# A change to a kernel

A Trainium2 kernel in Tile. Each change is traced through the code before it is run; then its result is given, and at the end why.

## The inputs

From the reference program:

~~~python
D_MODEL = 1024
BATCH = 1
SEQ = 256
DEPTH = 2
MEM_LEN = 256
HEAD_DIM = 64
N_SB_HEADS = 8
N_FOX_HEADS = 8
N_MEM_HEADS = 4
MEM_HEAD_DIM = 128
SB_W = N_SB_HEADS * HEAD_DIM
FOX_W = N_FOX_HEADS * HEAD_DIM
MEM_W = N_MEM_HEADS * MEM_HEAD_DIM
N_BRANCH = 3
IN_W = 3 * SB_W + 3 * FOX_W + N_FOX_HEADS + MEM_W
D_FF = ((8 * D_MODEL // 3 + 127) // 128) * 128
Q_BLOCK = 128
RMS_EPS = 1e-6
N_A_LAYERS = DEPTH // 2
N_B_LAYERS = DEPTH - N_A_LAYERS
CONV_WIDTH = 3
D_FF_2 = 2816
N_HEADS = 8
QK_NOPE_DIM = 128
QK_ROPE_DIM = 64
V_HEAD_DIM = 128
Q_LORA_RANK = 512
KV_LORA_RANK = 256
ROPE_THETA = 10000.0
_drawn_inputs = setup_inputs
def setup_inputs(seed=0):
    out = dict(first_inputs(seed))
    for name, value in second_inputs(seed + 1).items():
        if name != "x":
            out[name + "_2"] = value
    return out
def setup_inputs(seed=0):
    import zlib
    import numpy as np
    out = dict(_drawn_inputs(seed))
    spreads = {}
    factors = {'mem_norm_g': 4.584,
     'b_gate': 5.597,
     'a_mix_norm_2': 3.342,
     'b_mix_norm_2': 8.0,
     'b_q_norm_2': 8.0,
     'kv_in_norm_2': 8.0,
     'kv_norm_2': 8.0,
     'ffn_norm_2': 5.321,
     'final_norm_2': 2.793}
    for name, (base, spread) in spreads.items():
        noise = np.random.default_rng([zlib.crc32(name.encode()), seed]).standard_normal(out[name].shape)
        drawn = base * np.exp(spread * noise) if base else spread * noise
        out[name] = __import__('jax').numpy.asarray(drawn.astype(out[name].dtype))
    for name, factor in factors.items():
        out[name] = (out[name] * factor).astype(out[name].dtype)
    return out
~~~

## The kernel

This version passes the check below. Parts that the changes do not touch are left out, as marked.

~~~python
import math
from contextlib import ExitStack
import numpy as np
import concourse.bass as bass
import concourse.tile as tile
from concourse import mybir
F32 = mybir.dt.float32
F32R = mybir.dt.float32r
AF = mybir.ActivationFunctionType
ALU = mybir.AluOpType
AX = mybir.AxisListType
PSUM = bass.MemoryType.PSUM
DRAM = bass.MemoryType.DRAM
P = 128
D = 1024
S = 256
NT = 2
KD = D // P
DFF = 2816
KF = DFF // P
DEPTH = 2
EPS = 1e-6
NEG = -1.0e30
def _by_k(w):
    return w.reshape(w.shape[0] // P, P, w.shape[1])
def _by_col(w):
    k, n = w.shape[0] // P, w.shape[1] // P
    return w.reshape(k, P, n, P).transpose(2, 1, 0, 3).reshape(n, P, k * P)
def _side_by_side(parts):
    return _by_k(np.concatenate(parts, axis=1))
def _woven(parts):
    return np.stack([_by_col(p) for p in parts], axis=1).reshape(-1, P, parts[0].shape[0])
def _pairs(a):
    n, p, w = a.shape
    return a.reshape(n // 2, 2, p, w).transpose(0, 2, 1, 3).reshape(n // 2, p, 2 * w)
def _head_cols(w, first, width, stride, n):
    return w.reshape(w.shape[0], n, stride)[:, :, first:first + width].reshape(w.shape[0], n * width)
def _halves(w):
    return w.reshape(-1, 2, 4, 64).transpose(0, 2, 1, 3).reshape(w.shape)
def _w_in(I, l):
    w = I["w_in"][l]
    o = np.cumsum([0, 512, 512, 512, 512, 512, 512, 8, 512])
    p = {n: w[:, o[i]:o[i + 1]] for i, n in enumerate(["qs", "ks", "vs", "qf", "kf", "vf", "f", "qm"])}
    return {n: _halves(a) if n in ("qs", "ks", "qf", "kf") else a for n, a in p.items()}
def _br(I, l, name):
    return _pairs(_by_col(I[name][l]))
def _pad_cols(w, n):
    out = np.zeros((w.shape[0], n), w.dtype)
    out[:, :w.shape[1]] = w
    return out
def _three(w):
    a = _by_k(w)
    a = np.concatenate([a, np.zeros((1,) + a.shape[1:], a.dtype)])
    return a.reshape(3, 3, P, -1).transpose(0, 2, 1, 3).reshape(3, P, -1)
def _gains(I):
    rows = []
    for l in range(DEPTH):
        rows += [I["ffn1_pre_g"][l], I["ffn1_post_g"][l], I["mix_pre_g"][l], I["mix_post_g"][l],
                 I["ffn2_pre_g"][l], I["ffn2_post_g"][l]]
    rows += [I["mem_norm_g"], I["a_mix_norm_2"][0], I["ffn_norm_2"][0], I["kv_in_norm_2"],
             I["b_mix_norm_2"][0], I["ffn_norm_2"][1], I["final_norm_2"]]
    rows.append(np.concatenate([I["b_q_norm_2"][0], I["kv_norm_2"], np.zeros(256, np.float32)]))
    return np.stack(rows)
GAIN = {n: i for i, n in enumerate(
    [f"{n}{l}" for l in range(DEPTH) for n in ("ffn1_pre", "ffn1_post", "mix_pre", "mix_post", "ffn2_pre", "ffn2_post")]
    + ["mem", "a_mix", "ffnA", "kv_in", "b_mix", "ffnB", "final", "small"])}
def _per_partition(I):
    cols = []
    for l in range(DEPTH):
        cols.append(I["b_gate"][l].reshape(24, P).T)
    cols.append(I["a_conv_2"][0].reshape(3, 8, P).transpose(2, 1, 0).reshape(P, 24))
    for l in range(DEPTH):
        cols.append(I["ffn_conv_2"][l].reshape(3, 44, P).transpose(2, 1, 0).reshape(P, 132))
    bf = np.zeros((P, DEPTH), np.float32)
    bf[:8] = I["b_forget"].T
    cols.append(bf)
    return np.ascontiguousarray(np.concatenate(cols, axis=1))
PP_BGATE, PP_ACONV, PP_FCONV, PP_BF, PP_N = 0, 48, 72, 336, 338
def _consts():
    i = np.arange(P)
    after = (i[:, None] > i[None, :])
    strict = (i[:, None] < i[None, :])
    cmask = np.where(i[None, :] <= i[:, None], 0.0, NEG)
    inv = (1.0 / (np.float32(10000.0) ** (np.arange(0, 64, 2, dtype=np.float32) / np.float32(64)))).astype(np.float32)
    ang = np.arange(S, dtype=np.float32)[:, None] * inv[None, :]
    cos, sin = np.cos(ang).astype(np.float32), np.sin(ang).astype(np.float32)
    tok = lambda a: a.reshape(NT, P, 32).transpose(1, 0, 2).reshape(P, 64)
    ones = np.ones((P, P))
    return np.concatenate([after, ones, strict, cmask, tok(cos), tok(sin)], axis=1).astype(np.float32)
C_AFTER, C_ONES, C_STRICT, C_CMASK, C_COS, C_SIN, C_N = 0, 128, 256, 384, 512, 576, 640
class Act:
    def __init__(self, prog, nk):
        n = -(-nk // 4)
        self.hi = [prog.t4(F32R, "acth") for _ in range(n)]
        self.lo = [prog.t4(F32R, "actl") for _ in range(n)]
    def h(self, k, ts=slice(0, S)):
        return self.hi[k // 4][:, k % 4, ts]
    def l(self, k, ts=slice(0, S)):
        return self.lo[k // 4][:, k % 4, ts]
    def part(self, k, n, t):
        ts = slice(t * P, t * P + P)
        return [x[k // 4][:, k % 4:k % 4 + n, ts] for x in (self.hi, self.lo)]
    def blocks(self, k, n):
        return [x[k // 4][:, k % 4:k % 4 + n] for x in (self.hi, self.lo)]
class Task:
    def __init__(self, gen, due):
        self.gen, self.due, self.alive = gen, due, True
class Program:
    NW = 8
    NB4 = 18
    NB2 = 13
    NR = 5
    NG = 3
    FINE = 3
    DELAY = dict(across=5000, first=4000, pT=3000, sb_half=16000, sb_z=3500, sb_ln=4500, sb_cum=2000, sb_w=3000,
                 sb_o=2600, decay=8000, fox_gap=4000, att_o=1000, fox_p=7000, mem_gap=4000, mem_p=6500, mem_norm=20000,
                 conv0=3000, conv_gap=3000, cf_gap=3000, kv=6000, q=4000, rope=4500, lat_gap=3500, lat_o=500,
                 lat_p=5000, n_conv=4000, n_ffnA=4000, n_q=4000, n_mla=4000, n_ffn1=11000, n_mix=6500, n_ffn2=6500)
    TAIL = 6
    HEAD = 6
    HEAD0 = 2
    WARM = 9
    def __init__(self, nc, tc, ctx, stop=None):
        self.nc, self.tc, self.stop = nc, tc, stop
        self.sources = {}
        pool = lambda name, **kw: ctx.enter_context(tc.tile_pool(name=name, bufs=1, **kw))
        self.cp, self.wp, self.ap_, self.sp = pool("const"), pool("w"), pool("act"), pool("work")
        self.pm, self.pz, self.pt = [pool(n, space=PSUM) for n in ("pmm", "pz", "ptr")]
        self.dp = pool("dram", space=DRAM)
        self.now, self.tasks, self.inside = 0.0, [], False
    def spawn(self, gen, delay=0):
        t = Task(gen, self.now + delay)
        self.tasks.append(t)
        self.pump()
        return t
    def step(self, t):
        self.inside = True
        try:
            t.due = max(self.now, t.due) + next(t.gen)
        except StopIteration:
            t.alive = False
            self.tasks.remove(t)
        self.inside = False
    def pump(self):
        while not self.inside:
            due = [t for t in self.tasks if t.due <= self.now]
            if not due:
                return
            self.step(min(due, key=lambda t: t.due))
    def tick(self, ns):
        self.now += ns
        self.pump()
    def join(self, *tasks):
        assert not self.inside
        for t in tasks:
            while t is not None and t.alive:
                n = min(self.tasks, key=lambda t: t.due)
                self.now = max(self.now, n.due)
                self.step(n)
    def following(self, task, gen):
        yield from self.wait(task)
        yield from gen
    def wait(self, *tasks):
        while any(t.alive for t in tasks):
            yield 400
    def t4(self, dt=F32, name="t4", shape=(4, S)):
        return self.ap_.tile([P] + list(shape), dt, tag="t4", bufs=self.NB4, name=name)
    def t2(self, dt=F32, name="t2", shape=(512,)):
        return self.sp.tile([P] + list(shape), dt, tag="t2", bufs=self.NB2, name=name)
    def col(self, n, name):
        return self.sp.tile([P, n], F32, tag="col", bufs=16, name=name)
    def mm_bank(self, name="mm"):
        return self.pm.tile([P, 512], F32, tag="mm", bufs=4, name=name)
    def z_bank(self):
        return self.pz.tile([P, 512], F32, tag="z", bufs=2, name="z")
    def tr_bank(self):
        return self.pt.tile([P, 512], F32, tag="tr", bufs=2, name="tr")
    def dram(self, name, shape, fn):
        self.sources[name] = fn
        return self.nc.dram_tensor(name, tuple(shape), F32, kind="ExternalInput").ap()
    def weights(self, name, n, w, fn):
        return self.dram(name, (n, P, w), fn)
    def take(self, src, i):
        nc, w = self.nc, src.shape[2]
        raw = self.wp.tile([P, 1024], F32, tag="raw", bufs=self.NR, name="raw")
        hi = self.wp.tile([P, 1024], F32R, tag="hi", bufs=self.NW, name="hi")
        lo = self.wp.tile([P, 1024], F32R, tag="lo", bufs=self.NW, name="lo")
        nc.sync.dma_start(out=raw[:, :w], in_=src[i])
        nc.scalar.copy(out=hi[:, :w], in_=raw[:, :w])
        nc.vector.tensor_tensor(out=lo[:, :w], in0=raw[:, :w], in1=hi[:, :w].bitcast(F32), op=ALU.subtract)
        return hi, lo
    def gain(self, name, half=False):
        g = self.sp.tile([P, D], F32, tag="gain", bufs=self.NG, name="gain")
        self.nc.sync.dma_start(out=g, in_=self.gains[GAIN[name]].partition_broadcast(P))
        if half:
            self.nc.gpsimd.tensor_scalar(out=g, in0=g, scalar1=0.5, scalar2=1.0, op0=ALU.mult, op1=ALU.mult)
        return g
    def mm_a(self, outs, x, k, t, hi, lo, first, last):
        nc = self.nc
        ts = slice(t * P, t * P + P)
        for ps, cs in outs:
            nc.tensor.matmul(ps, x.h(k, ts), hi[:, cs], start=first, stop=False)
            nc.tensor.matmul(ps, x.h(k, ts), lo[:, cs], start=False, stop=False)
        for ps, cs in outs:
            nc.tensor.matmul(ps, x.l(k, ts), hi[:, cs], start=False, stop=last)
        self.tick(sum(3 * ps.shape[1] / 2.4 for ps, _ in outs))
    def mm_b(self, ps, x, hi, lo, nk, base=0):
        nc = self.nc
        for k in range(nk):
            c = slice(base + k * P, base + k * P + P)
            nc.tensor.matmul(ps, hi[:, c], x.h(k), start=k == 0, stop=False)
            nc.tensor.matmul(ps, hi[:, c], x.l(k), start=False, stop=False)
            nc.tensor.matmul(ps, lo[:, c], x.h(k), start=False, stop=k == nk - 1)
            self.tick(3 * S / 2.4)
    def cols_b(self, src, blocks, x, nk, per, evac):
        ps = chunk = None
        for b in blocks:
            if b % per == 0:
                chunk = self.take(src, b // per)
            if b % 2 == 0:
                ps = self.mm_bank().rearrange("p (a q) -> p a q", q=S)
            self.mm_b(ps[:, b % 2], x, *chunk, nk, base=(b % per) * nk * P)
            if b % 2:
                evac(b - 1, ps)
    def rows_a(self, chunks, outs, x, done, head=0, tail=0, ready=(None, None)):
        nk = len(chunks)
        held = []
        ready = list(ready)
        def run(t, part):
            self.join(ready[t])
            for k, c in part:
                self.mm_a(outs[t], x, k, t, *c, first=k == 0, last=k == nk - 1)
        for k in range(nk):
            held.append((k, chunks[k]()))
            if k < head:
# ... lines 236 to 249 left out
        for t in range(NT):
# ... lines 251 to 255 left out
            done(t)
    def whole(self, src, nk, per=1):
        kept = {}
        def one(k):
            if k % per == 0:
                kept[0] = self.take(src, k // per)
            w = src.shape[2] // per
            return [c[:, (k % per) * w:(k % per) * w + w] for c in kept[0]]
        return [lambda k=k: one(k) for k in range(nk)]
    def banks(self, n, w=512):
        ps = [[self.mm_bank(f"acc{t}{a}")[:, :w] for a in range(n)] for t in range(NT)]
        return ps, [[(p, slice(w * a, w * a + w)) for a, p in enumerate(ps[t])] for t in range(NT)]
    def split(self, dst, src, lo_engine=None):
        self.nc.scalar.copy(out=dst[0], in_=src)
        (lo_engine or self.nc.vector).tensor_tensor(out=dst[1], in0=src, in1=dst[0].bitcast(F32), op=ALU.subtract)
    def transposed(self, *parts):
        ps, w = self.tr_bank(), 0
        for n in parts:
            for c in range(n.shape[1] // P):
                self.nc.tensor.transpose(ps[:, w * P:w * P + P], n[:, c * P:c * P + P], self.ident)
                w += 1
        self.tick(w * 107)
        return ps[:, :w * P].rearrange("p (c q) -> p c q", q=P)
    def transpose_split(self, n, dst):
        self.split(dst, self.transposed(n))
    def rstd(self, sums):
        nc = self.nc
        v, r = self.col(1, "v"), self.col(1, "r")
        if len(sums) == 2:
            nc.vector.tensor_scalar(out=v, in0=sums[0], scalar1=sums[1], scalar2=EPS, op0=ALU.add, op1=ALU.add)
        else:
            nc.vector.tensor_scalar(out=v, in0=sums[0], scalar1=EPS, scalar2=None, op0=ALU.add)
        nc.gpsimd.tensor_tensor(out=r, in0=v, in1=self.mhalf, op=ALU.pow)
        return r
    def mean_sq(self, src, scale):
        junk = self.sp.tile([P, 512], F32, tag="junk", bufs=1, name="junk")
        ss = self.col(1, "ss")
        self.nc.scalar.activation(out=junk[:, :src.shape[1]], in_=src, func=AF.Square, scale=scale, accum_out=ss)
        return ss
    def row_rstd(self, h):
        return self.rstd([self.mean_sq(h[:, a * 512:a * 512 + 512], 1.0 / math.sqrt(D)) for a in range(2)])
    def nrm(self, w=512):
        return self.sp.tile([P, 512], F32, tag="nrm", bufs=3, name="nrm")[:, :w]
    def scaled(self, src, r, g):
        n = self.nrm(src.shape[1])
        self.nc.vector.scalar_tensor_tensor(out=n, in0=src, scalar=r, in1=g, op0=ALU.mult, op1=ALU.mult)
        return n
    def pre_gain(self, t, g, x, r, delay):
        h = self.h[t]
        ns = []
        for a in range(2):
            cs = slice(a * 512, a * 512 + 512)
            ns.append(self.nrm())
            self.nc.vector.tensor_tensor(out=ns[a], in0=h[:, cs], in1=g[:, cs], op=ALU.mult)
        yield delay
        for a in range(2):
            self.transpose_split(ns[a], x.part(4 * a, 4, t))
        if r is not None:
            self.nc.gpsimd.tensor_copy(out=r[:, t:t + 1], in_=self.row_rstd(h))
    def pre_norm(self, t, g, x, delay, h=None):
        h = self.h[t] if h is None else h
        r = self.row_rstd(h)
        ns = [self.scaled(h[:, a * 512:a * 512 + 512], r, g[:, a * 512:a * 512 + 512]) for a in range(2)]
        yield delay
        for a in range(2):
            self.transpose_split(ns[a], x.part(4 * a, 4, t))
    def residual(self, t, ps, post):
        nc, h = self.nc, self.h[t]
        if post is not None:
            r = self.rstd([self.mean_sq(p, 1.0 / math.sqrt(D)) for p in ps])
        for a in range(2):
            cs = slice(a * 512, a * 512 + 512)
            if post is None:
                nc.vector.tensor_tensor(out=h[:, cs], in0=ps[a], in1=h[:, cs], op=ALU.add)
                continue
            y = self.sp.tile([P, 512], F32, tag="y", bufs=2, name="y")
            nc.vector.scalar_tensor_tensor(out=y, in0=ps[a], scalar=r, in1=post[:, cs], op0=ALU.mult, op1=ALU.mult)
            nc.vector.tensor_tensor(out=h[:, cs], in0=h[:, cs], in1=y, op=ALU.add)
    def row_scales(self):
        return self.sp.tile([P, NT], F32, tag="rows", bufs=2, name="rows")
    def across(self, r, ready):
        rb = self.sp.tile([P, S], F32, tag="rb", bufs=1, name="rb")
        def make():
# ... lines 339 to 341 left out
            for t in range(NT):
                d = self.sp.tile([P, P], F32, tag="diag", bufs=2, name="diag")
                nc.vector.tensor_scalar(out=d, in0=self.ident, scalar1=r[:, t:t + 1], scalar2=None, op0=ALU.mult)
                ds.append(d)
            yield self.DELAY["across"]
            ps = self.tr_bank()
            for t in range(NT):
                nc.tensor.matmul(ps[:, t * P:t * P + P], self.ones32, ds[t], start=True, stop=True)
            nc.vector.tensor_copy(out=rb, in_=ps[:, :S])
        return rb, self.spawn(make())
    def both(self, rb):
        return rb.unsqueeze(1).broadcast_to((P, 2, S))
    def out_proj(self, src, nk, x, post, nxt, tail=None, before={}):
        ps, outs = self.banks(2)
        tasks = []
        tail = self.TAIL if tail is None else tail
        def then(t):
            self.residual(t, ps[t], post)
            yield from nxt(t)
        chunks = self.whole(src, nk)
        def chunk(k):
            self.join(*before.get(k, ()))
            return chunks[k]()
        self.rows_a([lambda k=k: chunk(k) for k in range(nk)], outs, x, lambda t: tasks.append(self.spawn(then(t))), tail=tail)
        return tasks
    def ffn(self, name, gw, uw, dw, l, x, r, ready, mid, nxt, early=None):
        nc = self.nc
        head = self.weights(f"{name}_gu0", KD, 1024, lambda I: _side_by_side([I[gw][l][:, :512], I[uw][l][:, :512]]))
        src = self.weights(f"{name}_gu", 36, 1024, lambda I: _woven([I[gw][l][:, 512:], I[uw][l][:, 512:]]))
        dsrc = self.weights(f"{name}_dn", KF, D, lambda I: _by_k(I[dw][l]))
        hT = Act(self, KF)
        ps, outs = self.banks(2)
        def first(t):
            sg, a = self.t2(name="sg"), self.t2(name="ga")
            nc.scalar.activation(out=sg, in_=ps[t][0], func=AF.Silu, scale=r[:, t:t + 1])
            nc.vector.scalar_tensor_tensor(out=a, in0=ps[t][1], scalar=r[:, t:t + 1], in1=sg, op0=ALU.mult, op1=ALU.mult)
            yield self.DELAY["first"]
            self.transpose_split(a, hT.part(0, 4, t))
        rb, made = self.across(r, ready)
        self.rows_a(self.whole(head, KD), outs, x, lambda t: self.spawn(first(t)), head=early or self.HEAD, ready=ready)
        rb = self.both(rb)
        self.join(made)
        for c in range(4, KF):
            bank = self.mm_bank("gu").rearrange("p (a q) -> p a q", q=S)
            for i in range(2):
                self.mm_b(bank[:, i], x, *self.take(src, 2 * (c - 4) + i), KD)
            y = self.t2(name="gy", shape=(2, S))
            nc.vector.tensor_tensor(out=y, in0=bank, in1=rb, op=ALU.mult)
            nc.scalar.activation(out=y[:, 0], in_=y[:, 0], func=AF.Silu)
            nc.gpsimd.tensor_tensor(out=y[:, 0], in0=y[:, 0], in1=y[:, 1], op=ALU.mult)
            self.split([d[:, 0] for d in hT.blocks(c, 1)], y[:, 0], nc.gpsimd)
        return self.out_proj(dsrc, KF, hT, mid(), nxt)
    def softmax(self, z, nh, nk, scale):
        nc = self.nc
        m, sums = self.col(nh, "m"), self.col(nh, "sums")
        p = self.t2(name="p", shape=(nh, nk))
        nc.vector.tensor_reduce(out=m, in_=z, axis=AX.X, op=ALU.max, negate=True)
        if scale != 1.0:
            nc.vector.tensor_scalar(out=m, in0=m, scalar1=scale, scalar2=None, op0=ALU.mult)
        for i in range(nh):
            self.last_exp = nc.scalar.activation(out=p[:, i], in_=z[:, i], func=AF.Exp, bias=m[:, i:i + 1], scale=scale,
                                                 accum_out=sums[:, i:i + 1])
        return p, sums
    def weighted(self, p, sums, nh, nk, v, d, o):
        nc = self.nc
        pT = self.t2(name="pT", shape=(nh, nk // P, P))
        nc.scalar.copy(out=pT.rearrange("p h a q -> p (h a) q"), in_=self.transposed(p.rearrange("p h k -> p (h k)")))
        yield self.DELAY["pT"]
        ps = self.tr_bank()
        for i in range(nh):
            for a in range(nk // P):
# ... lines 413 to 418 left out
    def keep_before(self, x, engine):
        x = x.rearrange("p (j q) -> p j q", q=P)
        engine.tensor_tensor(out=x, in0=x, in1=self.strict.unsqueeze(1).broadcast_to((P, 4, P)), op=ALU.mult)
    def stick_breaking(self, q, k, v, x):
        tasks = []
        for e in range(2):
            tasks.append(self.spawn(self.stick_breaking_half(e, q, k, v, x)))
            yield self.DELAY["sb_half"]
        yield from self.wait(*tasks)
    def stick_breaking_half(self, e, q, k, v, x):
        nc = self.nc
        rows = slice(64 * e, 64 * e + 64)
        units = []
        for a, b in ((1, 1), (0, 1), (0, 0)):
            z = self.z_bank()
            for j in range(4):
                nc.tensor.matmul(z[:, j * P:j * P + P], k[rows, j, a * P:a * P + P], q[rows, j, b * P:b * P + P],
# ... lines 436 to 438 left out
            nc.scalar.activation(out=lb, in_=z, func=AF.Abs)
            nc.scalar.activation(out=lb, in_=lb, func=AF.Exp, scale=-1.0)
            nc.scalar.activation(out=lb, in_=lb, func=AF.Ln, bias=1.0)
            nc.vector.scalar_tensor_tensor(out=lb, in0=z, scalar=0.0, in1=lb, op0=ALU.min, op1=ALU.subtract)
            nc.vector.tensor_tensor(out=ln, in0=lb, in1=z, op=ALU.subtract)
            if a == b:
                self.keep_before(ln, nc.vector)
            hl = [self.t2(F32R, name=f"ln{n}") for n in "hl"]
            self.split(hl, ln, nc.gpsimd)
            units.append((a, b, lb, hl))
            yield self.DELAY["sb_z"]
        yield self.DELAY["sb_ln"]
        w, keep = {}, None
        for a, b, lb, hl in units:
            cum = self.tr_bank()
            nc.tensor.matmul(cum, self.after, hl[0], start=True, stop=False)
            nc.tensor.matmul(cum, self.after, hl[1], start=False, stop=a == b)
# ... lines 456 to 462 left out
            if a == b:
                self.keep_before(lb, nc.gpsimd)
            w[a, b] = lb
            yield self.DELAY["sb_cum"]
        yield self.DELAY["sb_w"]
        o = []
        for b in range(NT):
            ps = self.tr_bank()
            for j in range(4):
                for a in range(b + 1):
# ... lines 473 to 480 left out
    def decay(self, f, bias, got):
# ... lines 482 to 484 left out
        nc.scalar.activation(out=sp, in_=f, func=AF.Abs, bias=b8)
        nc.scalar.activation(out=sp, in_=sp, func=AF.Exp, scale=-1.0)
        nc.scalar.activation(out=sp, in_=sp, func=AF.Ln, bias=1.0)
        nc.vector.tensor_scalar(out=m, in0=f, scalar1=b8, scalar2=0.0, op0=ALU.add, op1=ALU.min)
        nc.vector.tensor_tensor_scan(out=c, data0=m, data1=sp, initial=0.0, op0=ALU.add, op1=ALU.subtract)
        cd = self.dp.tile([8, S], F32, tag="cd", bufs=2, name="cd")
        nc.sync.dma_start(out=cd, in_=c)
# ... lines 492 to 495 left out
        cq = self.sp.tile([P, NT, 8], F32, tag="cq", bufs=1, name="cq")
        tr = self.tr_bank()
        for t in range(NT):
            nc.tensor.transpose(tr[:, t * 8:t * 8 + 8], c[:, t * P:t * P + P], self.ident[:8, :8])
# ... lines 500 to 502 left out
        for i in range(2):
            nc.gpsimd.tensor_tensor(out=c0[:, 4 * i:4 * i + 4], in0=ck[i][:, :, :P], in1=cm, op=ALU.subtract)
            nc.gpsimd.tensor_tensor(out=ck[i][:, :, P:], in0=ck[i][:, :, P:], in1=cm, op=ALU.subtract)
        got += [cq, ck, c0]
    def forgetting(self, q, k, v, decay, x, before):
        yield from self.wait(*before)
        o = [self.t2(name="o", shape=(8, 64)) for _ in range(NT)]
        for t in range(NT):
            nh = 4 // (t + 1)
            tasks = []
            for e in range(2):
                for j0 in range(0, 4, nh):
                    tasks.append(self.spawn(self.forgetting_unit(t, e, j0, nh, q, k, v, decay, o[t])))
                    yield self.DELAY["fox_gap"]
            yield from self.wait(*tasks)
            yield self.DELAY["att_o"]
            self.transpose_split(o[t].rearrange("p h d -> p (h d)"), x.part(0, 4, t))
    def forgetting_unit(self, t, e, j0, nh, q, k, v, decay, o):
        nc = self.nc
        cq, ck, c0 = decay
        n = (t + 1) * P
        rows = slice(64 * e, 64 * e + 64)
        z = self.z_bank().rearrange("p (h k) -> p h k", k=n)
        for i in range(nh):
            nc.tensor.matmul(z[:, i], q[rows, j0 + i, t * P:t * P + P], k[rows, j0 + i, :n], start=True, stop=True)
        self.tick(860)
        h0 = 4 * e + j0
        for i in range(nh):
            h = h0 + i
            key = c0[:, h] if t == 0 else ck[h // 4][:, h % 4]
            nc.vector.scalar_tensor_tensor(out=z[:, i], in0=z[:, i], scalar=cq[:, t, h:h + 1], in1=key,
                                           op0=ALU.add, op1=ALU.subtract)
        p, sums = self.softmax(z, nh, n, 1.0)
        yield self.DELAY["fox_p"]
        yield from self.weighted(p, sums, nh, n, lambda a, i: v[:, a, (h0 + i) * 64:(h0 + i) * 64 + 64], 64, o[:, h0:h0 + nh])
    def memory_attention(self, q, k, v, x, before):
        yield from self.wait(*before)
        o = [self.t2(name="o", shape=(4, P)) for _ in range(NT)]
        for t in range(NT):
            tasks = []
            for h0 in range(0, 4, 2):
                tasks.append(self.spawn(self.memory_unit(t, h0, q, k, v, o[t])))
                yield self.DELAY["mem_gap"]
            yield from self.wait(*tasks)
            yield self.DELAY["att_o"]
            self.transpose_split(o[t].rearrange("p h d -> p (h d)"), x.part(0, 4, t))
    def memory_unit(self, t, h0, q, k, v, o):
        nc = self.nc
        z = self.z_bank().rearrange("p (h k) -> p h k", k=S)
        for i in range(2):
            nc.tensor.matmul(z[:, i], q[:, h0 + i, t * P:t * P + P], k[:, h0 + i], start=True, stop=True)
        self.tick(860)
        p, sums = self.softmax(z, 2, S, P ** -0.5)
        yield self.DELAY["mem_p"]
        yield from self.weighted(p, sums, 2, S, lambda a, i: v[:, a, (h0 + i) * P:(h0 + i) * P + P], P, o[:, h0:h0 + 2])
    def to_sbuf(self, dst, scale=None):
        def evac(b, ps):
            if scale is None:
                self.nc.vector.tensor_copy(out=dst[:, b:b + 2], in_=ps)
            else:
                self.nc.scalar.mul(out=dst[:, b:b + 2], in_=ps, mul=scale)
        return evac
    def memory_norm(self):
        x, g = Act(self, KD), self.gain("mem")
        def one(t):
            m = self.t4(name="memrow", shape=(D,))
            self.nc.sync.dma_start(out=m, in_=self.mem[t * P:t * P + P, :])
            yield from self.pre_norm(t, g, x, self.DELAY["mem_norm"], h=m)
        return x, [self.spawn(one(t)) for t in range(NT)]
    def memory_kv(self, l, x, ready):
        nc = self.nc
        ksrc = self.weights(f"mem_k{l}", 4, 1024, lambda I: _by_col(I["w_mem_kv"][l][:, :512]))
        vsrc = self.weights(f"mem_v{l}", 4, 1024, lambda I: _pairs(_by_k(I["w_mem_kv"][l][:, 512:])))
        k = self.t4(name="mem_k")
        v = self.t4(name="mem_v", shape=(NT, 512))
        self.join(*ready)
        self.cols_b(ksrc, range(4), x, KD, 1, self.to_sbuf(k))
        ps, outs = self.banks(1)
        self.rows_a(self.whole(vsrc, KD, 2), outs, x, lambda t: nc.scalar.copy(out=v[:, t], in_=ps[t][0]))
        return k, v
    def mixer(self, l, x, ready, mem, post, nxt):
# ... lines 584 to 593 left out
        def done(t):
            nc.scalar.copy(out=vs[:, t], in_=ps[t][0])
            nc.vector.tensor_copy(out=vf[:, t], in_=ps[t][1])
        self.rows_a(self.whole(src_v, KD), outs, x, done, ready=ready, tail=2)
        def proj(n, scale=None):
            dst = self.t4(name=n)
            self.cols_b(part(n), range(4), x, KD, 1, self.to_sbuf(dst, scale))
            return dst
        self.tc.keep_in_program_order(nc.scalar.preload_act_table_set("natural_log_exp_and_others"))
        f = self.mm_bank("f")
        self.mm_b(f[:, :S], x, *self.take(src_f, 0), KD)
        decay = []
        td = self.spawn(self.decay(f[:8, :S], PP_BF + l, decay))
        o = [Act(self, 4) for _ in range(3)]
        qs, ks = proj("qs", 0.125), proj("ks")
        tasks = [self.spawn(self.stick_breaking(qs, ks, vs, o[0]))]
        qf, kf = proj("qf", 0.125), proj("kf")
        tasks.append(self.spawn(self.forgetting(qf, kf, vf, decay, o[1], [td, tasks[0]])))
        qm = proj("qm")
        tasks.append(self.spawn(self.memory_attention(qm, mk, mv, o[2], [tasks[1]])))
        gates = [self.t4(name="gate") for _ in range(6)]
        def bias(b, ps):
            for i in range(2):
                j = b + i
                c = PP_BGATE + 24 * l + j
                nc.vector.tensor_scalar(out=gates[j // 4][:, j % 4], in0=ps[:, i], scalar1=self.pp[:, c:c + 1], scalar2=None, op0=ALU.add)
        self.cols_b(src_g, range(24), x, KD, 1, bias)
        self.join(*tasks)
        with self.tc.issue_after(self.last_exp.ins):
            for g in gates:
                nc.scalar.activation(out=g, in_=g, func=AF.Sigmoid)
        merged = Act(self, KD)
        for b in range(0, KD, 2):
            parts = []
            for i in range(3):
                chunk = self.take(src_br[i], b // 2)
                ps = self.mm_bank("br").rearrange("p (a q) -> p a q", q=S)
                for a in range(2):
# ... lines 632 to 634 left out
                nc.vector.tensor_tensor(out=y, in0=ps, in1=gates[j // 4][:, j % 4:j % 4 + 2], op=ALU.mult)
                parts.append(y)
            nc.gpsimd.tensor_tensor(out=parts[0], in0=parts[0], in1=parts[1], op=ALU.add)
            nc.gpsimd.tensor_tensor(out=parts[0], in0=parts[0], in1=parts[2], op=ALU.add)
            self.split(merged.blocks(b, 2), parts[0], nc.gpsimd)
        return self.out_proj(src_out, KD, merged, post, nxt)
    def conv3(self, y, ps, col):
        nc = self.nc
        w = [self.pp[:, col + i:col + i + 1] for i in range(3)]
        nc.scalar.mul(out=y, in_=ps, mul=w[2])
        for i in (1, 2):
            nc.vector.scalar_tensor_tensor(out=y[:, i:], in0=ps[:, :S - i], scalar=w[2 - i], in1=y[:, i:], op0=ALU.mult, op1=ALU.add)
    def conv_mixer(self, x, r, ready, nxt):
        nc = self.nc
        cols = lambda I, a, b: [I["a_w_in_2"][0][:, D * i + a:D * i + b] for i in (1, 2, 0)]
        head = self.weights("a_in0", KD, 768, lambda I: _side_by_side(cols(I, 0, 256)))
        src = self.weights("a_in", 18, 1024, lambda I: _woven(cols(I, 256, D)))
        dsrc = self.weights("a_out", KD, D, lambda I: _by_k(I["a_w_out_2"][0]))
        y = Act(self, KD)
        ps = [[self.mm_bank("ca"), self.mm_bank("cb")[:, :S]] for _ in range(NT)]
        outs = [[(p[0], slice(0, 512)), (p[1], slice(512, 768))] for p in ps]
        rows = []
        def first(t):
            cc, p, b = [self.t2(name=n)[:, :S] for n in ("cc", "cp", "cb")]
            nc.scalar.mul(out=cc, in_=ps[t][0][:, :S], mul=r[:, t:t + 1])
            nc.vector.scalar_tensor_tensor(out=p, in0=ps[t][0][:, S:], scalar=r[:, t:t + 1], in1=cc, op0=ALU.mult, op1=ALU.mult)
            nc.scalar.mul(out=b, in_=ps[t][1], mul=r[:, t:t + 1])
            rows.append((p, b))
            if t:
                self.spawn(second(), self.DELAY["conv0"])
        def finish(c, p, b):
            z = self.t2(name="cz")[:, :S]
            self.conv3(z, p, PP_ACONV + 3 * c)
            nc.vector.tensor_tensor(out=z, in0=b, in1=z, op=ALU.mult)
            return z
        def second():
            for c in range(2):
                s = slice(c * P, c * P + P)
                ps = self.transposed(*[rows[t][i][:, s] for i in range(2) for t in range(NT)]).rearrange("p (i t) q -> p i (t q)", i=2)
                self.split([d[:, 0] for d in y.blocks(c, 1)], finish(c, ps[:, 0], ps[:, 1]), nc.gpsimd)
                yield self.DELAY["conv_gap"]
        rb, made = self.across(r, ready)
        self.rows_a(self.whole(head, KD), outs, x, first, head=self.HEAD, ready=ready)
        self.join(made)
        for c in range(2, KD):
            bank, bank2 = self.mm_bank("cv"), self.mm_bank("cv")
            parts = [bank[:, :S], bank[:, S:], bank2[:, :S]]
            for i in range(3):
                self.mm_b(parts[i], x, *self.take(src, 3 * (c - 2) + i), KD)
            cc, p = [self.t2(name=n)[:, :S] for n in ("cc", "cp")]
            nc.vector.tensor_tensor(out=cc, in0=parts[0], in1=rb, op=ALU.mult)
            nc.vector.tensor_tensor(out=p, in0=parts[1], in1=cc, op=ALU.mult)
            nc.gpsimd.tensor_tensor(out=p, in0=p, in1=rb, op=ALU.mult)
            z = finish(c, p, parts[2])
            nc.gpsimd.tensor_tensor(out=z, in0=z, in1=rb, op=ALU.mult)
            self.split([d[:, 0] for d in y.blocks(c, 1)], z, nc.gpsimd)
        return self.out_proj(dsrc, KD, y, None, nxt)
    def conv_ffn(self, l, x, r, ready, nxt):
        nc = self.nc
        cols = lambda I, a, b: [I["ffn_w_up_2"][l][:, DFF * i + a:DFF * i + b] for i in range(2)]
        head = self.weights(f"cf_up0{l}", KD, 1024, lambda I: _side_by_side(cols(I, 0, 512)))
        src = self.weights(f"cf_up{l}", 36, 1024, lambda I: _woven(cols(I, 512, DFF)))
        dsrc = self.weights(f"cf_dn{l}", KF, D, lambda I: _by_k(I["ffn_w_down_2"][l]))
        hT = Act(self, KF)
        ps, outs = self.banks(2)
        rows = []
        def finish(c, gu):
            y = self.t2(name="cy", shape=(2, S))
            for i in range(2):
                self.conv3(y[:, i], gu[:, i], PP_FCONV + 132 * l + 3 * (c + KF * i))
            nc.scalar.activation(out=y[:, 0], in_=y[:, 0], func=AF.Silu)
            nc.gpsimd.tensor_tensor(out=y[:, 0], in0=y[:, 0], in1=y[:, 1], op=ALU.mult)
            self.split([d[:, 0] for d in hT.blocks(c, 1)], y[:, 0], nc.gpsimd)
        def first(t):
            gu = [self.t2(name=n) for n in ("cg", "cu")]
            nc.scalar.mul(out=gu[0], in_=ps[t][0], mul=r[:, t:t + 1])
            nc.vector.tensor_scalar(out=gu[1], in0=ps[t][1], scalar1=r[:, t:t + 1], scalar2=None, op0=ALU.mult)
            rows.append(gu)
            if t:
                self.spawn(second(), self.DELAY["conv0"])
        def second():
            for c in range(4):
                s = slice(c * P, c * P + P)
                finish(c, self.transposed(*[rows[t][i][:, s] for i in range(2) for t in range(NT)]).rearrange("p (i t) q -> p i (t q)", i=2))
                yield self.DELAY["cf_gap"]
# ... lines 720 to 723 left out
        for c in range(4, KF):
            bank = self.mm_bank("cf").rearrange("p (a q) -> p a q", q=S)
            for i in range(2):
                self.mm_b(bank[:, i], x, *self.take(src, 2 * (c - 4) + i), KD)
            gu = self.t2(name="cgu", shape=(2, S))
            nc.vector.tensor_tensor(out=gu, in0=bank, in1=rb, op=ALU.mult)
            finish(c, gu)
        return self.out_proj(dsrc, KF, hT, None, nxt)
    def rope(self, src, n, t):
        nc = self.nc
        out = self.t2(name="rope")[:, :n * 64].rearrange("p (n h c) -> p n h c", h=2, c=32)
        tmp = self.t2(name="ropet")[:, :n * 64].rearrange("p (n h c) -> p n h c", h=2, c=32)
        x = src.rearrange("p (n h c) -> p n h c", h=2, c=32)
        cs, sn = [self.cst[:, c + 32 * t:c + 32 * t + 32].unsqueeze(1).broadcast_to((P, n, 32)) for c in (C_COS, C_SIN)]
        for a in range(2):
            nc.vector.tensor_tensor(out=out[:, :, a], in0=x[:, :, a], in1=cs, op=ALU.mult)
            nc.vector.tensor_tensor(out=tmp[:, :, a], in0=x[:, :, 1 - a], in1=sn, op=ALU.mult)
        nc.gpsimd.tensor_tensor(out=out[:, :, 0], in0=out[:, :, 0], in1=tmp[:, :, 0], op=ALU.subtract)
        nc.gpsimd.tensor_tensor(out=out[:, :, 1], in0=out[:, :, 1], in1=tmp[:, :, 1], op=ALU.add)
        return out.rearrange("p n h c -> p (n h c)")
    def latent(self, xk, xq, rows, ready, nxt):
# ... lines 745 to 753 left out
        def factor(ps, t, n):
            c, rr = self.col(1, "c"), self.col(1, "rr")
            nc.gpsimd.tensor_scalar(out=c, in0=rows[:, t:t + 1], scalar1=1.0 / math.sqrt(n), scalar2=1.0, op0=ALU.mult, op1=ALU.mult)
            nc.gpsimd.tensor_tensor(out=rr, in0=self.rstd([self.mean_sq(ps, c)]), in1=rows[:, t:t + 1], op=ALU.mult)
            return rr
        ckv, cq = Act(self, 2), Act(self, 4)
        kr = self.t2(name="kr")[:, :S]
        ps1 = [self.mm_bank("dkv")[:, :320] for _ in range(NT)]
        def kv(t):
            ps = ps1[t]
            n = self.scaled(ps[:, :256], factor(ps[:, :256], t, 256), g[:, 512:768])
            rk = self.rope(ps[:, 256:320], 1, t)
            two = self.t2(name="kr2")[:, :P]
            for e in range(2):
                nc.vector.tensor_scalar(out=two[:, e * 64:e * 64 + 64], in0=rk, scalar1=rows[:, t:t + 1], scalar2=None, op0=ALU.mult)
            yield self.DELAY["kv"]
            self.transpose_split(n, ckv.part(0, 2, t))
            nc.vector.tensor_copy(out=kr[:, t * P:t * P + P], in_=self.transposed(two)[:, 0])
        tkv = []
        self.rows_a(self.whole(s_dkv, KD, 3)[:KD], [[(p, slice(0, 320))] for p in ps1], xk, lambda t: tkv.append(self.spawn(kv(t))),
                    head=KD, ready=ready[0])
        ps2, outs2 = self.banks(1)
        def qlat(t):
            n = self.scaled(ps2[t][0], factor(ps2[t][0], t, 512), g[:, :512])
            yield self.DELAY["q"]
            self.transpose_split(n, cq.part(0, 4, t))
        tq = []
        self.rows_a(self.whole(s_dq, KD, 2), outs2, xq, lambda t: tq.append(self.spawn(qlat(t))), head=KD, ready=ready[1])
        put = lambda dst, eng: (lambda b, ps: eng(out=dst[b // 4][:, b % 4:b % 4 + 2], in_=ps))
        self.join(*tkv)
# ... lines 784 to 788 left out
        def qrope(t):
            n = self.rope(ps4[t][0], 8, t)
            yield self.DELAY["rope"]
            nc.scalar.copy(out=qr[:, :, t * P:t * P + P], in_=self.transposed(n))
        tr = []
        self.rows_a(self.whole(s_uqr, 4, 2), outs4, cq, lambda t: tr.append(self.spawn(qrope(t))), tail=2)
        qn = [self.t4(name="qn") for _ in range(2)]
        self.cols_b(s_uqn, range(4), cq, 4, 2, put(qn, nc.scalar.copy))
        self.join(*tr)
        v = [self.t4(name="mv", shape=(8, P)) for _ in range(NT)]
        o = [self.t4(name="mo", shape=(8, P)) for _ in range(NT)]
        x = Act(self, KD)
        self.v_done = []
        att = [self.spawn(self.latent_half(0, qn, kn, qr, kr, v, o, x, []))]
        ps3, outs3 = self.banks(2)
        def done_v(t):
            for a in range(2):
                (nc.scalar.copy if a else nc.vector.tensor_copy)(out=v[t].rearrange("p h d -> p (h d)")[:, 512 * a:512 * a + 512], in_=ps3[t][a])
            self.v_done.append(t)
        self.rows_a(self.whole(s_uv, 2), outs3, ckv, done_v)
        self.cols_b(s_uqn, range(4, 8), cq, 4, 2, put(qn, nc.scalar.copy))
        att.append(self.spawn(self.latent_half(1, qn, kn, qr, kr, v, o, x, att[:1])))
        return self.out_proj(s_o, KD, x, None, nxt, tail=4, before={0: att[:1], 4: att[1:]})
    def latent_half(self, e, qn, kn, qr, kr, v, o, x, before):
        tasks = [[], []]
        for t, j0 in ((0, 0), (1, 0), (1, 2)):
            tasks[t].append(self.spawn(self.latent_unit(t, e, j0, qn, kn, qr, kr, v, o[t])))
            yield self.DELAY["lat_gap"]
        for t in range(NT):
            yield from self.wait(*tasks[t])
            yield self.DELAY["lat_o"]
            self.transpose_split(o[t].rearrange("p h d -> p (h d)")[:, 512 * e:512 * e + 512], x.part(4 * e, 4, t))
    def latent_unit(self, t, e, j0, qn, kn, qr, kr, v, o):
        nc = self.nc
        n, nh = (t + 1) * P, 4 // (t + 1)
        rows = slice(64 * e, 64 * e + 64)
        z = self.z_bank().rearrange("p (h k) -> p h k", k=n)
        for i in range(nh):
            j = j0 + i
# ... lines 828 to 835 left out
        h0 = 4 * e + j0
        yield from self.weighted(p, sums, nh, n, lambda a, i: v[a][:, h0 + i], P, o[:, h0:h0 + nh])
    def run(self, out):
        nc = self.nc
        self.gains = self.dram("gains", (20, D), _gains)
        ident = self.dram("ident", (P, P), lambda I: np.eye(P, dtype=np.float32))
        cst = self.dram("consts", (P, C_N), lambda I: _consts())
        ppd = self.dram("pp", (P, PP_N), _per_partition)
        xin = self.dram("x", (S, D), lambda I: I["x"].reshape(S, D))
        self.mem = self.dram("mem", (S, D), lambda I: I["mem"].reshape(S, D))
        self.h = [self.cp.tile([P, D], F32, tag=f"h{t}", name=f"h{t}") for t in range(NT)]
        self.ident = self.cp.tile([P, P], F32, name="ident")
        self.mhalf = self.cp.tile([P, 1], F32, name="mhalf")
        self.ones32 = self.cp.tile([P, P], F32, name="ones32")
        nc.vector.memset(self.mhalf, -0.5)
        nc.vector.memset(self.ones32, 1.0)
        g = self.cp.tile([P, KD], F32, name="g0")
        gd = self.dram("g0", (P, KD), lambda I: I["ffn1_pre_g"][0].reshape(KD, P).T)
        self.cst = self.cp.tile([P, C_N], F32, name="cst")
        self.pp = self.cp.tile([P, PP_N], F32, name="pp")
        self.strict = self.cst[:, C_STRICT:C_STRICT + P]
        self.cmask = self.cst[:, C_CMASK:C_CMASK + P]
        self.tri = self.cp.tile([P, 2 * P], F32R, name="tri")
        self.after, self.ones = self.tri[:, :P], self.tri[:, P:]
        def consts():
            nc.sync.dma_start(out=self.cst, in_=cst)
            nc.sync.dma_start(out=self.pp, in_=ppd)
            nc.scalar.copy(out=self.tri, in_=self.cst[:, C_AFTER:C_AFTER + 2 * P])
        x, r = Act(self, KD), self.row_scales()
        def rows(t):
            for a in range(2):
                cs = slice(a * 512, a * 512 + 512)
                nc.sync.dma_start(out=self.h[t][:, cs], in_=xin[t * P:t * P + P, cs])
                if t == a == 0:
                    nc.sync.dma_start(out=self.ident, in_=ident)
                    nc.sync.dma_start(out=g, in_=gd)
            yield 1e6
            for a in range(2):
                ps = self.transposed(self.h[t][:, a * 512:a * 512 + 512])
                hi, lo = x.part(4 * a, 4, t)
                for i in range(4):
                    gc = g[:, 4 * a + i:4 * a + i + 1]
                    nc.scalar.mul(out=hi[:, i], in_=ps[:, i], mul=gc)
                    nc.vector.scalar_tensor_tensor(out=lo[:, i], in0=ps[:, i], scalar=gc, in1=hi[:, i].bitcast(F32),
                                                   op0=ALU.mult, op1=ALU.subtract)
            yield 1000
            nc.gpsimd.tensor_copy(out=r[:, t:t + 1], in_=self.row_rstd(self.h[t]))
        ready = [self.spawn(rows(0))]
        warm = self.tr_bank()
        for _ in range(self.WARM):
            nc.tensor.matmul(warm[:, :P], self.ones32, self.ones32, start=True, stop=True)
        ready.append(self.spawn(self.following(ready[0], rows(1))))
        state = (x, r, ready)
        for l in range(DEPTH):
            state = self.layer(l, *state, consts if l == 0 else None)
            if state is None:
                return self.emit(out)
        x2, r2, g2 = Act(self, KD), self.row_scales(), self.gain("ffnA")
        ready = self.conv_mixer(*state, lambda t: self.pre_gain(t, g2, x2, r2, self.DELAY["n_conv"]))
        if self.stop == "conv":
            return self.emit(out, ready)
        gk, gq = self.gain("kv_in"), self.gain("b_mix")
        xk, xq, r3 = Act(self, KD), Act(self, KD), self.row_scales()
        ready = self.conv_ffn(0, x2, r2, ready, lambda t: self.pre_gain(t, gk, xk, r3, self.DELAY["n_ffnA"]))
        ready = [ready, [self.spawn(self.following(ready[t], self.pre_gain(t, gq, xq, None, self.DELAY["n_q"]))) for t in range(NT)]]
        if self.stop == "ffnA":
            return self.emit(out, ready[0])
        x4, r4, g4 = Act(self, KD), self.row_scales(), self.gain("ffnB")
        ready = self.latent(xk, xq, r3, ready, lambda t: self.pre_gain(t, g4, x4, r4, self.DELAY["n_mla"]))
        if self.stop == "mla":
            return self.emit(out, ready)
        gf = self.gain("final")
        def final(t):
            if self.stop != "ffnB":
                r = self.row_rstd(self.h[t])
                for a in range(2):
                    cs = slice(a * 512, a * 512 + 512)
                    nc.sync.dma_start(out=out[t * P:t * P + P, cs], in_=self.scaled(self.h[t][:, cs], r, gf[:, cs]))
            yield 0
        self.join(*self.conv_ffn(1, x4, r4, ready, final))
        if self.stop == "ffnB":
            self.emit(out)
    def layer(self, l, x, r, ready, consts):
        x2 = Act(self, KD)
        mem, g = [], []
        def mid():
            if consts:
                consts()
            mem.extend(self.memory_norm())
            g.append(self.gain(f"mix_pre{l}"))
            return self.gain(f"ffn1_post{l}", half=True)
        ready = self.ffn(f"ffn1_{l}", "ffn1_w_gate", "ffn1_w_up", "ffn1_w_down", l, x, r, ready, mid,
                         lambda t: self.pre_norm(t, g[0], x2, self.DELAY["n_ffn1"]), early=None if l else self.HEAD0)
        if self.stop == f"ffn1_{l}":
# ... lines 930 to 936 left out
        def mid2():
            g.append(self.gain("ffn1_pre1" if l == 0 else "a_mix"))
            return self.gain(f"ffn2_post{l}", half=True)
# ... lines 940 to 944 left out
    def emit(self, out, ready=()):
        self.join(*ready)
        for t in range(NT):
            self.nc.sync.dma_start(out=out[t * P:t * P + P, :], in_=self.h[t])
_ARRAYS = {}
def build(stop=None):
    import concourse.bacc as bacc
    nc = bacc.Bacc("TRN2", target_bir_lowering=False, num_devices=1, dynamic_dma_scratch_size=1024)
    out = nc.dram_tensor("out", (S, D), F32, kind="ExternalOutput").ap()
    with tile.TileContext(nc) as tc, ExitStack() as ctx:
        prog = Program(nc, tc, ctx, stop)
        with tc.manual_schedule(engines={mybir.EngineType.PE}):
            prog.run(out)
    return nc, prog.sources
def kernel(**inputs):
    from concourse.bass_utils import run_bass_kernel_spmd
    nc, sources = build()
    I = {k: np.asarray(v) for k, v in inputs.items()}
    arrays = {name: np.ascontiguousarray(fn(I)) for name, fn in sources.items()}
    r = run_bass_kernel_spmd(nc, [arrays], core_ids=[0])
    return r.results[0]["out"].reshape(1, S, D)
~~~

## The check

Each version is built for the chip and then run in the instruction-level simulator with its race detector on. The run must end, and the outputs must be finite and agree with the reference within bounds. A version can fail by a data race, a semaphore race, a deadlock, NaN or inf, wrong values, a read of memory that it has not written, or a refusal by the build. The simulator fills memory that was never written with NaN and refuses most reads of bytes that still belong to an earlier tile. Tile gives a tile its slot at its first write; tiles of one tag take their slots in the order in which the code first writes them, while other ready work may be reordered; a deadlock over slots is found when the kernel is built. The race detector takes semaphore waits and drains, with what follows from them, as order. Queue order serves between TensorE's matmuls and transposes, except in the row-tile case below; on another engine it does not order a compute instruction's write after an earlier compute instruction's read, whatever the distance. It also counts as data races, when nothing orders them, two engines on one PSUM bank and 32-partition quadrant, reads included; two matmuls from different row tiles of one tiling mode into one bank and quadrant; and two Pool instructions in which different Q7 cores both read or both write the same 16 partitions, the cores being counted from each operand's start partition. A wait on an engine's compute instruction covers its earlier compute instructions. Most reads of SBUF or PSUM bytes last written under another tensor's name are refused, padding included.

## Change 1, to the kernel above

~~~diff
--- before.py
+++ after.py
@@ -119,7 +119,7 @@
     TAIL = 6
     HEAD = 6
     HEAD0 = 2
-    WARM = 9
+    WARM = 4
     def __init__(self, nc, tc, ctx, stop=None):
         self.nc, self.tc, self.stop = nc, tc, stop
         self.sources = {}
@@ -180,14 +180,16 @@
         return self.nc.dram_tensor(name, tuple(shape), F32, kind="ExternalInput").ap()
     def weights(self, name, n, w, fn):
         return self.dram(name, (n, P, w), fn)
-    def take(self, src, i):
+    def take(self, src, i, parts=1):
         nc, w = self.nc, src.shape[2]
         raw = self.wp.tile([P, 1024], F32, tag="raw", bufs=self.NR, name="raw")
         hi = self.wp.tile([P, 1024], F32R, tag="hi", bufs=self.NW, name="hi")
         lo = self.wp.tile([P, 1024], F32R, tag="lo", bufs=self.NW, name="lo")
         nc.sync.dma_start(out=raw[:, :w], in_=src[i])
-        nc.scalar.copy(out=hi[:, :w], in_=raw[:, :w])
-        nc.vector.tensor_tensor(out=lo[:, :w], in0=raw[:, :w], in1=hi[:, :w].bitcast(F32), op=ALU.subtract)
+        for a in range(0, w, w // parts):
+            cs = slice(a, a + w // parts)
+            self.last_hi = nc.scalar.copy(out=hi[:, cs], in_=raw[:, cs])
+            nc.vector.tensor_tensor(out=lo[:, cs], in0=raw[:, cs], in1=hi[:, cs].bitcast(F32), op=ALU.subtract)
         return hi, lo
     def gain(self, name, half=False):
         g = self.sp.tile([P, D], F32, tag="gain", bufs=self.NG, name="gain")
@@ -878,10 +880,10 @@
                     nc.scalar.mul(out=hi[:, i], in_=ps[:, i], mul=gc)
                     nc.vector.scalar_tensor_tensor(out=lo[:, i], in0=ps[:, i], scalar=gc, in1=hi[:, i].bitcast(F32),
                                                    op0=ALU.mult, op1=ALU.subtract)
-            yield 1000
-            nc.gpsimd.tensor_copy(out=r[:, t:t + 1], in_=self.row_rstd(self.h[t]))
+            with self.tc.issue_after(self.last_hi.ins):
+                nc.gpsimd.tensor_copy(out=r[:, t:t + 1], in_=self.row_rstd(self.h[t]))
         ready = [self.spawn(rows(0))]
-        warm = self.tr_bank()
+        warm = self.z_bank()
         for _ in range(self.WARM):
             nc.tensor.matmul(warm[:, :P], self.ones32, self.ones32, start=True, stop=True)
         ready.append(self.spawn(self.following(ready[0], rows(1))))
~~~

### Trace

1. The hunks in order.
- `WARM = 9` becomes 4: the number of warm-up matmuls into one PSUM tile.
- `take` gains `parts=1`. The copy into `hi` and the subtract into `lo` become a loop over column slices, and `self.last_hi` holds the latest copy. Tags raw, hi and lo are touched.
- `rows(t)` loses `yield 1000`. The `row_rstd` call and the Pool copy into `r` now sit inside `self.tc.issue_after(self.last_hi.ins)`.
- `warm` moves from `tr_bank()` to `z_bank()`: PSUM tag z with 2 slots instead of tag tr with 2.

2. The loop in `take`. The printed callers all pass two arguments (`self.take(src, k // per)`, `self.take(src_f, 0)`, `self.take(src, 2 * (c - 4) + i)`), so `parts` is 1. With w = 1024, `range(0, 1024, 1024)` gives a = 0 only and `cs = slice(0, 1024)`. For `a_in0`, w = 768 gives one trip with slice(0, 768). For the 3 × 320 layout, w = 960 gives one trip with slice(0, 960). The bytes match the old `[:, :w]`, and so do the engines and the order: ACT writes hi, DVE reads raw and hi. The operands are unchanged, so the F32R rounding and the residue stay the same.

3. Does `self.last_hi` exist when `rows(0)` reads it? There is no initialisation in `__init__`. `ready = [self.spawn(rows(0))]` pumps the first step, which issues the DMAs and stops at `yield 1e6`, so the task is due at about 1,000,000. The warm loop calls no `tick`. Spawning `following` makes it poll every 400 ns. Then `layer` reaches `ffn`. Part of `layer` is left out, but the `self.ffn("ffn1_0"...)` call is printed, with only `Act` and definitions before it. In `ffn`, `self.across(r, ready)` spawns `make`, and spawning pumps only tasks due at the current time. `rows_a` then starts its loop with `held.append((k, chunks[k]()))`, and `chunks[0]()` calls `take`. The only thing that can carry time to 1e6 this early is `self.join(ready[t])` inside `run`, and `run` works on chunks already held. The first `take` therefore assigns `last_hi` before row task 0 resumes. The middle of `rows_a` is left out, but the printed append comes first in the trip. No attribute error follows.

4. Can `make` pull `rows(0)` early? `make`'s opening lines are left out. A task never calls `join` because of `assert not self.inside`, so it can only yield. That cannot advance task 0 either.

5. Is `.ins` available on the result of `nc.scalar.copy`? The kernel already uses `self.last_exp.ins` from `nc.scalar.activation`. The Trainium skill says a plain copy also runs on ScalarE, and the engine of `last_hi` is therefore ACT. That the copy builder returns the same kind of object is expected, though no printed line proves it. A small doubt stays.

6. What the edge orders. The block traces two Square activations on ACT (`mean_sq` for a = 0 and 1), one DVE `tensor_scalar`, one Pool `pow` and one Pool `tensor_copy`. Only the two ACT Squares receive a NoSync edge, each after the `last_hi` copy. Data waits for `ss`, `v` and `r` are still generated from tile accesses, because the edge adds order and removes none. There is no `yield` inside the `with`, so no other task's instructions fall into the block.

7. Could the edge close a cycle? Squares wait for the `last_hi` copy. That copy waits for its raw DMA and its hi slot. The first `ffn` has KD = 8 chunks against NW = 8 hi and 8 lo slots, and they are the first tiles of those tags. Chunk 0 takes slot 0 and chunk 7 takes slot 7, so none waits for a matmul. Raw has 5 slots: chunk 5 waits for chunk 0's copy and subtract, both free of the Squares. For t = 1, the last row task must finish before any t = 1 matmul is traced, since `run` joins `ready[t]` first, and `last_hi` is then at most chunk 7. The takes from chunk 8 onward come after `rows_a`. The junk tile has bufs=1, and its users are the Squares themselves in code order, with nothing the copy needs. No cycle forms.

8. The removed `yield 1000`. Before, `r[:, t]` was written one step after the transposes; now it is written in the same step. `first(t)` reads `r[:, t:t+1]` only after `done(t)`, which follows the join of `ready[t]`; the task is dead only after the write to `r` is traced. `make` reads both columns, and its wait lines are left out, but a task that waits on `ready` sees the same end condition, reached earlier. `self.h[t]` is fully loaded by two DMAs traced in the task's first step, ahead of the Squares. `residual` writes `h` much later, and Tile orders that write after the read.

9. The order between rows. `following` polls until task 0 is dead and then runs `rows(1)`, first step DMAs, then another 1e6. Time near 1,000,400 resumes it, and `join(ready[1])` brings it to about 2e6. Starting up to 1000 ns sooner only moves trace positions.

10. The warm tile in tag z. `z_bank` is `[P, 512]` F32, 2 KiB, one bank. PSUM stays at 4 + 2 + 2 = 8 banks. Four matmuls write columns 0:128 from `ones32`, which the earlier `memset` fills; nobody reads `warm`. The old tile was also unread, and its release depends only on its accessors, the warm-up matmuls. The next z tiles come in the mixer's `stick_breaking_half`, where j = 0..3 writes all 512 columns. Their reader `AF.Abs` on `z` covers columns written under the new tile. If a z tile reuses the warm bank, the writers are PE and PE with full 128-row operands, for which the queue order serves.

11. Stale bits in that bank: the warm matmuls use `start=True`. The Trainium skill's PSUM page says a first_mm matmul clears bits over the bank's quadrants and overwrites. The printed score matmuls of `forgetting_unit` and `memory_unit` also use `start=True, stop=True`; the flags in `stick_breaking_half` are on a left-out line untouched by the diff. Ones left in the bank are overwritten where those start.

12. The tr tag. The first `transposed` now takes tr slot 0 without warm before it. Tiles of tag tr keep their relative order, and one tile fewer cannot tighten the pool. PE's manual order puts four warm matmuls before the transposes, with no wait for any reader. The arithmetic of the output does not depend on the count.

13. Weighing. No fault was found on any schedule. The riskiest new access is the read of `self.last_hi` in `rows(0)`; it is closed by `held.append((k, chunks[k]()))` running before any join, while the task sleeps at `yield 1e6`. The remaining doubt is the builder's return value and the left-out lines of `rows_a`. The forecast is that the check is met.

Verdict before the run: it passes the check (chance of passing: 92 in 100).

### Result

The version passed the check.

## Why change 1 passed

A near version read memory that it had not written, or went out of bounds:

~~~text
RuntimeError: Attempt to read data for sbuf tensor rows_95 (id: 19) accessed memory that's uninitialized
~~~

From that version to this one:

~~~diff
--- before.py
+++ after.py
@@ -881,9 +881,6 @@
                     nc.vector.scalar_tensor_tensor(out=lo[:, i], in0=ps[:, i], scalar=gc, in1=hi[:, i].bitcast(F32),
                                                    op0=ALU.mult, op1=ALU.subtract)
-            self.spawn(scale(t), 1000)
-        def scale(t):
             with self.tc.issue_after(self.last_hi.ins):
                 nc.gpsimd.tensor_copy(out=r[:, t:t + 1], in_=self.row_rstd(self.h[t]))
-            yield 0
         ready = [self.spawn(rows(0))]
         warm = self.z_bank()
~~~

The riskiest point is when `r` is written relative to the end of the task `rows(t)`. Tile derives dependencies from the traced order, so the write to `r[:, t:t + 1]` must be traced before any read of it. Readers wait for `ready[t]`, for example through `self.join(ready[t])`, and that only means the generator has ended. In this version `nc.gpsimd.tensor_copy(out=r[:, t:t + 1], ...)` is the generator's last work, with no later `yield`, so a dead task implies a traced write.

In the near version the write sat in a separate task, `self.spawn(scale(t), 1000)`. `rows(t)` ended at once, and nothing in `ready` covered `scale(t)`. The message names `rows_95`, which matches the `row_scales` tile name.

The reader is likely the `diag` `tensor_scalar` in `make`, which uses `scalar1=r[:, t:t + 1]`. Its wait lines are left out, but `wait` polls every 400, which is less than 1000. `first(t)` is a less likely reader: one `mm_a` call over two 512-column outputs ticks 3 × 1024 / 2.4 = 1280, which already passes 1000. The message does not name the reading instruction.

The rule comes from the code (`wait` and `join` test `alive`) and from the message. `issue_after` adds an order edge only and replaces no wait on data.

On a chip. No chip run of this version is shown, and a pass in the simulator leaves that open.

The trace in hindsight. The forecast was right. Step 8 decided it: the task dies only after the write to `r` is traced. Step 13 instead ranks the read of `self.last_hi` as riskiest; the near run points at `r`. Step 10 is false in "PE and PE with full 128-row operands": the `stick_breaking_half` score matmuls take `rows = slice(64 * e, 64 * e + 64)`, so 64 rows. The pass shows no race was reported there. It also settles step 5's doubt: the result of `nc.scalar.copy` has a usable `.ins`. Steps 3, 4, 8 and 11 lean partly on left-out lines of `rows_a`, `make` and `stick_breaking_half`.

To carry over. When a write moves into or out of a generator task in a tracer like this one, check that each of its readers joins or waits on a task handle that stays alive until that write has been traced. A delayed child task that nobody joins does not count.
